# A change to a kernel

A Trainium2 kernel in raw Bass. Each change is traced through the code before it is run; then its result is given, and at the end why.

## The inputs

From the reference program:

~~~python
D_MODEL = 1024
BATCH = 1
SEQ = 256
DEPTH = 2
DEC_BATCH = 1
DEC_SEQ = 64
PAST_LEN = 128
CHUNK = 64
Q_BLOCK = 128
EPS = 1e-6
ROPE_THETA = 10000.0
H_A = 4
DK_A = 48
DV_A = 96
GATE_RANK = 16
GATE_TAU = 16.0
W_B = 256
CONV_W = 3
H_C = 4
D_C = 48
DV_C = 2 * D_C
MIX_WIDTH = H_A * DV_A + W_B + H_C * DV_C
IN_SIZES = (H_A * DK_A, H_A * DK_A, H_A * DV_A, GATE_RANK, H_A * DV_A,
            W_B, W_B, W_B, H_C * 2 * D_C, H_C * 2 * D_C, H_C * DV_C)
N_IN = sum(IN_SIZES)
D_FF = 2816
N_EXPERTS = 8
TOP_K = 2
D_FF_E = 3584
N_DENSE = (DEPTH + 1) // 2
N_MOE = DEPTH // 2
kernel_name = 'hymba_gla_conv_diffattn_streaming_step'
F32 = jnp.float32
_drawn_inputs = setup_inputs
def setup_inputs(seed: int = 0) -> dict:
    key = jax.random.key(seed)
    it = iter(list(jax.random.split(key, 32)))
    def nrm(shape, scale):
        return jax.random.normal(next(it), shape, F32) * scale
    def gain(shape):
        return 1.0 + 0.02 * jax.random.normal(next(it), shape, F32)
    return {
        'x_prompt': nrm((BATCH, SEQ, D_MODEL), 1.0),
        'x_sample': nrm((DEC_BATCH, DEC_SEQ, D_MODEL), 1.0),
        'state_gla': nrm((DEPTH, DEC_BATCH, H_A, DK_A, DV_A), 0.5),
        'state_conv': nrm((DEPTH, DEC_BATCH, CONV_W - 1, W_B), 1.0),
        'cache_k': nrm((DEPTH, DEC_BATCH, PAST_LEN, H_C, 2, D_C), 1.0),
        'cache_v': nrm((DEPTH, DEC_BATCH, PAST_LEN, H_C, DV_C), 1.0),
        'g_mix': gain((DEPTH, D_MODEL)),
        'w_in': nrm((DEPTH, D_MODEL, N_IN), D_MODEL ** -0.5),
        'w_g2': nrm((DEPTH, GATE_RANK, H_A * DK_A), GATE_RANK ** -0.5),
        'b_g2': nrm((DEPTH, H_A * DK_A), 0.1),
        'g_gla': gain((DEPTH, DV_A)),
        'w_conv': nrm((DEPTH, CONV_W, W_B), CONV_W ** -0.5),
        'g_q': gain((DEPTH, D_C)),
        'g_k': gain((DEPTH, D_C)),
        'lambda_q1': nrm((DEPTH, D_C), 0.1),
        'lambda_k1': nrm((DEPTH, D_C), 0.1),
        'lambda_q2': nrm((DEPTH, D_C), 0.1),
        'lambda_k2': nrm((DEPTH, D_C), 0.1),
        'g_sub': gain((DEPTH, DV_C)),
        'w_out': nrm((DEPTH, MIX_WIDTH, D_MODEL), MIX_WIDTH ** -0.5),
        'g_ffn': gain((DEPTH, D_MODEL)),
        'ffn_w_gate': nrm((N_DENSE, D_MODEL, D_FF), D_MODEL ** -0.5),
        'ffn_w_up': nrm((N_DENSE, D_MODEL, D_FF), D_MODEL ** -0.5),
        'ffn_w_down': nrm((N_DENSE, D_FF, D_MODEL), D_FF ** -0.5),
        'w_router': nrm((N_MOE, D_MODEL, N_EXPERTS), D_MODEL ** -0.5),
        'moe_w_gate': nrm((N_MOE, N_EXPERTS, D_MODEL, D_FF_E), D_MODEL ** -0.5),
        'moe_w_up': nrm((N_MOE, N_EXPERTS, D_MODEL, D_FF_E), D_MODEL ** -0.5),
        'moe_w_down': nrm((N_MOE, N_EXPERTS, D_FF_E, D_MODEL), D_FF_E ** -0.5),
    }
def setup_inputs(seed=0):
    import zlib
    import numpy as np
    out = dict(_drawn_inputs(seed))
    spreads = {}
    factors = {'g_gla': 8.863, 'g_sub': 4.133, 'g_ffn': 3.105}
    for name, (base, spread) in spreads.items():
        noise = np.random.default_rng([zlib.crc32(name.encode()), seed]).standard_normal(out[name].shape)
        drawn = base * np.exp(spread * noise) if base else spread * noise
        out[name] = jnp.asarray(drawn.astype(out[name].dtype))
    for name, factor in factors.items():
        out[name] = (out[name] * factor).astype(out[name].dtype)
    return out
~~~

## The kernel

This version passes the check below. Parts that the changes do not touch are left out, as marked.

~~~python
from contextlib import ExitStack
from itertools import zip_longest
import numpy as np
import concourse.bass as bass
from concourse import mybir
F32 = mybir.dt.float32
FR = mybir.dt.float32r
BF = mybir.dt.bfloat16
I32 = mybir.dt.int32
U32 = mybir.dt.uint32
ALU = mybir.AluOpType
ACT = mybir.ActivationFunctionType
AX_X = mybir.AxisListType.X
P = 128
D = 1024
KB = D // P
SEQ, DEC, PAST = 256, 64, 128
T = SEQ + DEC
TILES = [(0, 128), (128, 128), (256, 64)]
NT = len(TILES)
CH = 64
CHUNKS = [(0, 0), (0, 64), (1, 0), (1, 64), (2, 0)]
H = 4
DK = 48
DV = 96
HW = 64
GR = 16
DEPTH = 2
EPS = 1e-6
FF = 2816
FB = FF // P
NE = 8
FE = 3584
FC = FE // 512
FEB = FE // P
MAXB = 3
LAM0 = [0.8 - 0.6 * float(np.exp(-0.3 * l)) for l in range(DEPTH)]
SC = DK ** -0.5
QA, KA, VA, GA, RA = 0, 192, 384, 768, 784
BB, CB, HB = 1168, 1424, 1680
QC, KC, VC = 1936, 2320, 2704
CONST = {}
_at = 0
for _name, _w in [("ident", 128), ("tri", 128), ("ones", 128), ("scan", T), ("cc", NT * DK), ("ss", NT * DK),
                  ("tok", NT), ("iota8", 8), ("slot", MAXB * P), ("attm", H * CH), ("kpad", NT * 2), ("qpad", NT * 2), ("qscale", 1)]:
    CONST[_name] = (_at, _w)
    _at += _w
CONST_W = _at
CUT = KB * P
CR = 3
RING = 3
SLOT = 2 * CUT
HALF = FB // 2
UNITS = []
CUTS = []
def _unit(u, cuts):
    UNITS.append(u)
    for j, c in enumerate(cuts):
        CUTS.append((len(UNITS) - 1, j) + c)
for _l in range(DEPTH):
    for _n, _c in (("kc", KC), ("qc", QC)):
        _unit(("in", _l, _c, 256), [(_n, _l, 0), (_n, _l, 1)])
        _unit(("in", _l, _c + 256, 128), [(_n, _l, 2)])
    for _n, _c in (("qa", QA), ("ka", KA)):
        _unit(("in", _l, _c, 192), [(_n, _l, 0), (_n, _l, 1)])
    for _n, _c in (("vc", VC), ("va", VA)):
        _unit(("in", _l, _c, 256), [(_n, _l, 0), (_n, _l, 1)])
        _unit(("in", _l, _c + 256, 128), [(_n, _l, 2)])
    for _n, _c in (("bb", BB), ("cb", CB), ("hb", HB)):
        _unit(("in", _l, _c, 256), [(_n, _l, 0), (_n, _l, 1)])
    _unit(("in", _l, RA, 256), [("ra", _l, 0), ("ra", _l, 1)])
    _unit(("in", _l, RA + 256, 128), [("ra", _l, 2)])
    for _c in range(2):
        for _j in range(2):
            _unit(("wo", _l, _c, _j), [("wo", _l, _c, 2 * _j), ("wo", _l, _c, 2 * _j + 1)])
    if _l == 0:
        for _j in range(HALF):
            UNITS += [("g", _j), ("u", _j)]
            for _i in range(2):
                CUTS += [(len(UNITS) - 2, _i, "g", 2 * _j + _i), (len(UNITS) - 1, _i, "u", 2 * _j + _i)]
        for _c in range(2):
            for _j in range((HALF + 1) // 2):
                _unit(("d", _c, _j), [("d", _c, _m) for _m in range(2 * _j, min(2 * _j + 2, HALF))])
QN = {c[2:]: q for q, c in enumerate(CUTS)}
LAST_CUT = {c[0]: q for q, c in enumerate(CUTS)}
N_IN = 25
NWO = KB // 2
KC0 = [QN["kc", l, 0] for l in range(DEPTH)]
WO0 = [QN["wo", l, 0, 0] for l in range(DEPTH)]
G0 = QN["g", 0]
DN0 = QN["d", 0, 0]
WO_RING = "SSTDCCTO"
DN_RING = "SSODCCTT"
XT_RING = "CTCTSSOD"
def is_last_row_cut(c):
    return (c[2] == "wo" and c[5] == NWO - 1) or (c[2] == "d" and c[4] == HALF - 1)
ROW_CUTS = [q for q, c in enumerate(CUTS) if c[2] in ("wo", "d") and not is_last_row_cut(c)]
PIECE = 2048
UE = 3 * FC
NP = 2 * UE
PR = 7
SR = 3
assert 2 * NP % PR == 0 and 2 * NP % SR == 0 and PR * PIECE >= RING * SLOT
STRAIGHT = NE // 2 - 1
PSLOT = [6] + [(len(UNITS) + j) % RING for j in range(RING)] + [3, 4, 5]
AWAY = 100000.0
WIDE = FC // 2
GROUPS = [(8 * _g, 4, (2 * _g, 2 * _g + 1)) for _g in range(WIDE)] + [(8 * WIDE, 2, (FC - 1,))]
HT_AT = [_a + 2 * _n + 5 + _i for _a, _n, _ms in GROUPS[:-1] for _i in range(2)] + [4 * FC + 7]
SILU_AT = {_a + _n - 1 + SR: (_a + _n, _ms) for _a, _n, _ms in GROUPS}
GATED_AT = {_a + 2 * _n - 1 + SR: (_a + 2 * _n, _ms) for _a, _n, _ms in GROUPS}
def gate_up(q):
    a, n, ms = GROUPS[min(q // 8, WIDE)]
    up, s = divmod(q - a, n)
    return up, s, ms
X_AT = NP - 3
HEADS = NT * H
FILL = [("vc", 2), ("va", 0), ("va", 1), ("va", 2), ("bb", 0), ("bb", 1), ("cb", 0), ("cb", 1), ("hb", 0), ("hb", 1), ("ra", 0), ("ra", 1)]
Q_FILL = 12
# ... lines 120 to 124 left out
for _l in range(DEPTH):
    JOBS["C"] += [c[2:] for c in CUTS[KC0[_l]:KC0[_l] + N_IN]]
# ... lines 127 to 141 left out
    JOBS["O"] += [("oc", _l, t) for t in range(NT)]
    JOBS["D"] += [("ss", 2 * _l)] * _l + [("R", 2 * _l), ("gl", _l, 0), ("gl", _l, 1), ("att", _l, 0), ("att", _l, 1)]
    JOBS["D"] += [("U", _l, 0), ("U", _l, 1), ("oa", _l, 2), ("oa", _l, 0), ("oa", _l, 1), ("U", _l, 2)]
    for _o in range(KB):
        JOBS[WO_RING[_o]].append(("wo", _l, _o))
    if _l == 0:
        JOBS["D"] += [("ss", 1), ("R", 1)]
        for _f in range(FB):
            JOBS["C"].append(("g", _f))
            JOBS["T"].append(("u", _f))
        for _o in range(KB):
            JOBS[DN_RING[_o]].append(("dT", _o))
JOBS["S"] += [("xk", t, 0) for t in (0, 2, 1)]
JOBS["C"] += [("xk", t, 1) for t in range(NT)]
JOBS["D"] += [("lg",), ("lgr",), ("own",)]
JOBS["T"] += [("rk",), ("cnt",)]
class PsumRing:
    def __init__(self, banks, jobs, full, free):
        self.banks, self.full, self.free = banks, full, free
        self.n = {j: i for i, j in enumerate(jobs)}
        assert len(self.n) == len(jobs)
        self.count = len(jobs)
    def bank(self, job):
        return self.banks[self.n[job] % len(self.banks)]
    def begin(self, pe, job):
        n = self.n[job]
        if n >= len(self.banks):
            pe.wait_ge(self.free, n - len(self.banks) + 1)
        return self.bank(job)
    def filled(self, job):
        return self.n[job] + 1
    emptied = filled
class Steps:
    def __init__(self, eng, sem):
        self.eng, self.sem, self.n = eng, sem, 0
    def __call__(self, ins):
        self.wait(self.mark(ins))
    def mark(self, ins):
        ins.then_inc(self.sem, 1)
        self.n += 1
        return self.n
    def wait(self, n):
        self.eng.wait_ge(self.sem, n)
def build(nc, A, O):
    (y_p, y_s, k_p, v_p, gla_p, conv_p, k_s, v_s, gla_s, conv_s) = O
    hx = nc.dram_tensor("token_rows", (T, D), F32, kind="Internal").ap()
    table = nc.dram_tensor("slot_table", (P * MAXB * NE, 4), F32, kind="Internal").ap()
    with ExitStack() as ctx:
        def sb(name, shape, dt=F32, stack=ctx):
            return stack.enter_context(nc.sbuf_tensor(name, shape, dt))
        def sem(name):
            return ctx.enter_context(nc.semaphore(name))
        banks = [ctx.enter_context(nc.psum_tensor(f"bank{i}", [P, 512], F32)) for i in range(4)]
        score_banks = ctx.enter_context(nc.psum_tensor("bank45", [P, 2, 512], F32))
        banks += [score_banks[:, 0], score_banks[:, 1]]
        banks += [ctx.enter_context(nc.psum_tensor(f"bank{i}", [P, 512], F32)) for i in (6, 7)]
        scores_of = score_banks[:, :, 0:256]
        RC = PsumRing(banks[0:2], JOBS["C"], sem("C_full"), sem("C_free"))
        RT = PsumRing(banks[2:4], JOBS["T"], sem("T_full"), sem("T_free"))
        RS = PsumRing(banks[4:6], JOBS["S"], sem("S_full"), sem("S_free"))
        RO = PsumRing(banks[6:7], JOBS["O"], sem("O_full"), sem("O_free"))
        RD = PsumRing(banks[7:8], JOBS["D"], sem("D_full"), sem("D_free"))
        RING_OF = {"C": RC, "T": RT, "S": RS, "O": RO, "D": RD}
        layers = ExitStack()
        xT_lo = sb("xT_lo", [P, KB, T], FR, layers)
        Rb = sb("Rb", [P, T], F32, layers)
        layers.close()
# ... lines 209 to 216 stand in the diff
        fT = sb("fT", [P, 2, T], F32, mixed_)
        mixed_.close()
        sg = sb("sg", [P, 2, T], F32, before)
        before.close()
        raw = sb("raw", [P, PR * PIECE])
        const = sb("const_sb", [P, CONST_W])
        pcol = sb("pcol", [P, 60])
        bc = sb("bc", [P, 576])
        wga = sb("wga", [P, DEPTH, KB, GR])
        wg2 = sb("wg2", [HW, DEPTH, 2, P])
        wr = sb("wr", [P, KB, NE])
        small_ss = sb("small_ss", [P, 18 * DEPTH, 8])
        small_rs = sb("small_rs", [P, 18 * DEPTH, 8])
        var = sb("var", [P, DEPTH + 1, NT])
        rstd = sb("rstd", [P, DEPTH + 1, NT])
        half_neg = sb("half_neg", [P, 8])
        tri_bf = sb("tri_bf", [P, P], BF)
        ones_bf = sb("ones_bf", [P, P], BF)
        lamt = sb("lamt", [P, 2, DEPTH])
        neglam = sb("neglam", [P, DEPTH])
        def C(name, rows=P):
            a, w = CONST[name]
            return const[0:rows, a:a + w]
        ident = C("ident")
        cc = C("cc").rearrange("p (t d) -> p t d", t=NT)
        ssn = C("ss").rearrange("p (t d) -> p t d", t=NT)
        def gcol(norm):
            at = (norm % 2) * 16 + (norm // 2) * 8
            return pcol[:, at:at + 8]
        def wconv(l, j, b):
            at = 32 + l * 6 + j * 2 + b
            return pcol[:, at:at + 1]
        def bg2(l, pair):
            return pcol[:, 44 + 2 * l + pair:45 + 2 * l + pair]
        bq = bc[:, 0:192].rearrange("p (w l d) -> p w l d", w=2, l=DEPTH)
        bl = bc[:, 192:576].rearrange("p (v l d) -> p v l d", v=4, l=DEPTH)
        def ycol(w, l, k):
            at = 48 + 6 * w + 3 * l + k
            return pcol[:, at:at + 1]
        front = ExitStack()
        xhat = sb("xhat", [P, NT, D], F32, front)
        xR = sb("xR", [P, KB, T], F32, front)
        xT_hi = sb("xT_hi", [P, KB, T], FR, front)
        sqx = sb("sqx", [P, 2, T], F32, front)
        acc = sb("acc", [P, T], F32, front)
        diag = sqx[:, 0]
        R2 = acc
        up = sb("up", [P, 2, T + 4], F32, front)
        pkr = sb("pkr", [P, 8, HW], F32, front)
        pv = sb("pv", [P, H * DV], F32, front)
        att = sb("att", [P, NT, H, CH], F32, front)
        S = sb("S", [P, len(CHUNKS) + 1, 2, DV], F32, front)
        mix = ExitStack()
        def mb(name, shape, dt=F32):
            return sb(name, shape, dt, mix)
        y_rows = ExitStack()
        y_hi = sb("y_hi", [P, KB, T], FR, y_rows)
        y_rows.close()
        qkT = mb("qkT", [P, 2, H, T])
        qT, kT = qkT[:, 0], qkT[:, 1]
        va = mb("va", [P, NT, H * DV])
        vc = mb("vc", [P, NT, H * DV])
        cbs = mb("cbs", [P, 2, T])
        yb = cbs[:]
        y_rows = ExitStack()
        sb("below_y_lo", [P, 10 * T], F32, y_rows)
        y_lo = sb("y_lo", [P, KB, T], FR, y_rows)
        y_rows.close()
        gla = mb("gla", [P, 9, 2, T])
        qr, kr, cum, d1, z, e1, ed, eb, qb = [gla[:, i] for i in range(9)]
        eq, ek = z, e1
        glaf = gla[:].rearrange("p i r n -> p (i r n)")
        sraT = glaf[:, 0:3 * T].rearrange("p (k n) -> p k n", k=3)
        bbs = glaf[:, 4 * T:6 * T].rearrange("p (b n) -> p b n", b=2)
        yv = glaf[:, 6 * T:6 * T + 2 * (T + 2)].rearrange("p (b n) -> p b n", b=2)
# ... lines 292 to 319 left out
        hT_hi = sb("hT_hi", [P, FB, T], FR, ffn)
        hT_lo = sb("hT_lo", [P, FB, T], FR, ffn)
# ... lines 322 to 328 left out
        hmT_hi = sb("hmT_hi", [P, FEB, P], FR)
        ye = sb("ye", [P, D])
        hm = sb("hm", [P, 2, 512])
        split_hi = sb("split_hi", [P, SR, PIECE], FR)
        split_lo = sb("split_lo", [P, SR, PIECE], FR)
# ... lines 334 to 367 left out
        xgT_hi = sb("xgT_hi", [P, KB, P], FR)
        xgT_lo = sb("xgT_lo", [P, KB, P], FR)
        hs = sb("hs", [P, 2, 512])
        first_only = ExitStack()
        Gown = sb("Gown", [P, NT, P], F32, first_only)
        first_only.close()
        last_hot = sb("last_hot", [P, NT * P], FR)
        sb("below_hmT_lo", [P, 384])
        loop_only = ExitStack()
        hmT_lo = sb("hmT_lo", [P, FEB, P], FR, loop_only)
        loop_only.close()
        def raw_piece(i):
            s = PSLOT[i % PR]
            return raw[:, s * PIECE:(s + 1) * PIECE]
        ident_in, const_in, prow_in, brow_in, x_in, w_small = sem("ident_in"), sem("const_in"), sem("prow_in"), sem("brow_in"), sem("x_in"), sem("w_small")
        gains_in = sem("gains_in")
        wga_in, wr_ready = sem("wga_in"), sem("wr_ready")
        prow_zero, wg2_zero, pool_zero, warm_zero, x_squared = sem("prow_zero"), sem("wg2_zero"), sem("pool_zero"), sem("warm_zero"), sem("x_squared")
        past_in, hist_in, s0_in = sem("past_in"), sem("hist_in"), sem("s0_in")
        ring_full = [sem(f"ring_full{i}") for i in range(RING)]
        piece_full = [sem(f"piece_full{i}") for i in range(PR)]
        hi_ready, lo_ready, piece_used, th_ready = sem("hi_ready"), sem("lo_ready"), sem("piece_used"), sem("th_ready")
        cut_hi_ready, cut_lo_ready, cut_used, hT_ready = sem("cut_hi_ready"), sem("cut_lo_ready"), sem("cut_used"), sem("hT_ready")
        xhi_ready, xlo_ready = sem("xhi_ready"), sem("xlo_ready")
        sqx_ready, acc_ready, var_ready, rstd_ready, diag_ready = (
            sem("sqx_ready"), sem("acc_ready"), sem("var_ready"), sem("rstd_ready"), sem("diag_ready"))
        tail_summed = sem("tail_summed")
        gain_ready, tables_ready, lam_exp = sem("gain_ready"), sem("tables_ready"), sem("lam_exp")
        rows_sq, ss_ready, rs_ready = sem("rows_sq"), sem("ss_ready"), sem("rs_ready")
        sq_ready = sem("sq_ready")
        ln_ready, d_ready, exps_ready, gk_ready, qb_ready = sem("ln_ready"), sem("d_ready"), sem("exps_ready"), sem("gk_ready"), sem("qb_ready")
        qk_normed, rope_ready = sem("qk_normed"), sem("rope_ready")
        yb_ready, hist_ready = sem("yb_ready"), sem("hist_ready")
        y_normed, yc2_ready = sem("y_normed"), sem("yc2_ready")
        sra_ready, ya_gated, silu_ready, yhi_ready, ylo_ready = sem("sra_ready"), sem("ya_gated"), sem("silu_ready"), sem("yhi_ready"), sem("ylo_ready")
        nm_ready, ratio_ready, am_ready = sem("nm_ready"), sem("ratio_ready"), sem("am_ready")
        k_out, v_out, st_out, cv_out = sem("k_out"), sem("v_out"), sem("st_out"), sem("cv_out")
        hx_out, gate_in, gate_out, M_ready = sem("hx_out"), sem("gate_in"), sem("gate_out"), sem("M_ready")
        G_ready, own_ready, tags_ready, idx_ready, pairs_ready = sem("G_ready"), sem("own_ready"), sem("tags_ready"), sem("idx_ready"), sem("pairs_ready")
        table_zero, table_out, table_in = sem("table_zero"), sem("table_out"), sem("table_in")
        idc_ready, isc_ready, xg_in, rows_out, masks_ready, now_ready = sem("idc_ready"), sem("isc_ready"), sem("xg_in"), sem("rows_out"), sem("masks_ready"), sem("now_ready")
        g_free, u_free = sem("g_free"), sem("u_free")
        last_token_ready, last_hot_ready, last_hi, last_lo = sem("last_token_ready"), sem("last_hot_ready"), sem("last_hi"), sem("last_lo")
        left_done = sem("left_done")
        y_back, last_full, y_summed, y_out = sem("y_back"), sem("last_full"), sem("y_summed"), sem("y_out")
        t_full, t_free, y_free = sem("t_full"), sem("t_free"), sem("y_free")
        pe_step, dve_step, act_step, pool_step = sem("pe_step"), sem("dve_step"), sem("act_step"), sem("pool_step")
        NS = 12
        heads_order = [("oc", 0), ("oa", 2), ("oa", 0), ("oa", 1), ("oc", 1), ("oc", 2)]
        def rs_slot(l, what, t):
            if what in ("oa", "oc"):
                return NS * l + 6 + heads_order.index((what, t))
            return {"kc": NS * l, "qc": NS * l + 3, "end": NS * DEPTH}[what] + t
        def ss_count(l, what, t):
            return rs_slot(l, what, t) + 1
        def wait_cut_used(eng, q):
            c = CUTS[q]
            if c[2] in ("wo", "d"):
                if is_last_row_cut(c):
                    R, job = (RING_OF[WO_RING[4 * c[4] + 3]], ("wo", c[3], 4 * c[4] + 3)) if c[2] == "wo" else \
                        (RING_OF[DN_RING[4 * c[3] + 3]], ("dT", 4 * c[3] + 3))
                    eng.wait_ge(R.full, R.filled(job))
                else:
                    eng.wait_ge(cut_used, ROW_CUTS.index(q) + 1)
            else:
                R = RT if c[2] == "u" else RC
                eng.wait_ge(R.full, R.filled(c[2:]))
        def raw_cut(q):
# ... lines 436 to 449 stand in the diff
            R, job = [(RING_OF[XT_RING[o]], ("xt", o)), (RING_OF[WO_RING[o]], ("wo", 0, o)),
                      (RING_OF[DN_RING[o]], ("dT", o)), (RING_OF[WO_RING[o]], ("wo", 1, o))][i]
            return R, job
        def outputs_left(eng):
            eng.wait_ge(v_out, 16 * 2 * DEPTH)
            eng.wait_ge(st_out, 16 * 4 * DEPTH)
            eng.wait_ge(cv_out, 16 * 2 * DEPTH)
        HALVES = [slice(0, 512), slice(512, 1024)]
        last_y_hi = xgT_hi[:].rearrange("p k n -> p (k n)")
        last_y_lo = xgT_lo[:].rearrange("p k n -> p (k n)")
        def y_rows_of(t, c):
            return y_p[0, P * t:P * t + P, c] if t < 2 else y_s[0, :, c]
        block = ctx.enter_context(nc.Block())
        @block.sync
        def _(sp):
            def cols(w, a, n):
                return w[:, a:a + n].rearrange("(k p) n -> p k n", p=P)
            def source(u):
                kind = u[0]
                if kind in ("g", "u"):
                    return cols(A["ffn_w_gate" if kind == "g" else "ffn_w_up"][0], 256 * u[1], 256), (KB, 256)
                if kind == "d":
                    n = min(4, FB - 4 * u[2])
                    return A["ffn_w_down"][0, 512 * u[2]:512 * u[2] + P * n, 512 * u[1]:512 * u[1] + 512].rearrange("(b p) n -> p b n", p=P), (n, 512)
                if kind == "wo":
                    return A["w_out"][u[1], 512 * u[3]:512 * u[3] + 512, 512 * u[2]:512 * u[2] + 512].rearrange("(b p) n -> p b n", p=P), (4, 512)
                return cols(A["w_in"][u[1]], u[2], u[3]), (KB, u[3])
            sp.wait_ge(prow_zero, 1)
            sp.dma_start(prow[0:16, :], A["g_mix"].rearrange("l (k p) -> (l k) p", p=P)).then_inc(prow_in, 16)
            sp.dma_start(prow[16:32, :], A["g_ffn"].rearrange("l (k p) -> (l k) p", p=P)).then_inc(prow_in, 16)
            sp.dma_start(prow[32:44, :], A["w_conv"].rearrange("l j (b p) -> (l j b) p", p=P)).then_inc(prow_in, 16)
            sp.dma_start(prow[44:48, :].rearrange("r (h d) -> r h d", d=HW)[:, :, 0:DK],
                         A["b_g2"].rearrange("l (r h d) -> (l r) h d", r=2, h=2)).then_inc(prow_in, 16)
            def head_gains():
                for w, name in enumerate(("g_gla", "g_sub")):
                    for k, a, b, d in ((0, 0, 96, 0), (0, 96, 128, 0), (1, 0, 64, 32), (1, 64, 128, 0), (2, 0, 32, 64), (2, 32, 128, 0)):
                        for l in range(DEPTH):
                            r = 6 * w + 3 * l + k
                            sp.dma_start(prow2[r:r + 1, a:b], A[name][l:l + 1, d:d + b - a]).then_inc(gains_in, 16)
            for n, u in enumerate(UNITS):
                if n == 0:
                    sp.wait_ge(x_in, 32)
                    continue
                if n == RING:
                    head_gains()
                if n == 2:
                    sp.dma_start(const[:, P:CONST_W], A["const"][:, P:CONST_W]).then_inc(const_in, 16)
                    for l in range(DEPTH):
                        sp.dma_start(wga[:, l], A["w_in"][l, :, GA:GA + GR].rearrange("(k p) n -> p k n", p=P)).then_inc(wga_in, 16)
                src, (b, w) = source(u)
                if n >= RING:
                    sp.wait_ge(cut_lo_ready, LAST_CUT[n - RING] + 1)
                sp.dma_start(ring[:, n % RING, 0:b * w].rearrange("p (b n) -> p b n", b=b), src).then_inc(ring_full[n % RING], 16)
            wg_v = A["moe_w_gate"][0].rearrange("e (k p) n -> e p k n", p=P)
            wu_v = A["moe_w_up"][0].rearrange("e (k p) n -> e p k n", p=P)
            wd_v = A["moe_w_down"][0].rearrange("e (c p b) n -> e c p b n", b=4, p=P)
            def pair(e, first, begin=False):
                for i in range(2 * NP):
                    h, q = divmod(i, NP)
                    j, half = q // 2, q % 2
                    if begin and i < PR:
                        if i == 0:
                            sp.wait_ge(rope_ready, 6 * DEPTH)
                            sp.wait_ge(RT.full, RT.filled(("tok", "va", 1, 2)))
                        elif i <= RING:
                            sp.wait_ge(cut_lo_ready, LAST_CUT[len(UNITS) - RING + i - 1] + 1)
                        elif i == RING + 1:
# ... lines 517 to 547 left out
        def _(pool):
            step = Steps(pool, pool_step)
            nc.gpsimd.memset(half_neg[:], -0.5).then_inc(pool_zero, 1)
            def rsqrt(slot, rows, n, width):
                v, r = small_ss[0:rows, slot, 0:width], small_rs[0:rows, slot, 0:width]
                step(nc.gpsimd.tensor_scalar(v, v, 1.0 / n, EPS, ALU.mult, ALU.add))
                nc.gpsimd.tensor_tensor(r, v, half_neg[0:rows, 0:width], ALU.pow).then_inc(rs_ready, 1)
            def rsqrt_scores(slot, rows, t):
                v, r, e = small_ss[0:rows, slot, 0:H], small_rs[0:rows, slot, 0:H], sm0e[0:rows]
# ... lines 557 to 562 left out
            def scaled(slot, rows, groups, a, done):
                pool.wait_ge(rs_ready, slot + 1)
                a = a.rearrange("p (g d) -> p g d", g=groups)
                nc.gpsimd.tensor_tensor(a, a, small_rs[0:rows, slot, 0:groups].unsqueeze(2).to_broadcast([rows, groups, 384 // groups]),
# ... lines 567 to 637 left out
            for l in range(DEPTH):
# ... lines 639 to 650 left out
                for what, t in heads_order:
# ... lines 652 to 654 left out
                    slot = rs_slot(l, what, t)
                    if what == "oa":
                        pool.wait_ge(ss_ready, ss_count(l, what, t))
                        rsqrt(slot, rows, DV, H)
                        pool.wait_ge(RD.free, RD.emptied(("oa", l, t)))
                        scaled(slot, rows, H, Ya[0:rows, t], y_normed)
                    else:
                        rsqrt_scores(slot, rows, t)
                        if t < 2:
                            pool.wait_ge(RO.free, RO.emptied(("oc", l, t)))
                            scaled(slot, rows, H, Yc[0:rows, t], y_normed)
# ... lines 666 to 725 left out
        def _(act):
# ... lines 727 to 738 left out
            def hi(q):
                if q >= len(CUTS):
                    return
                u, j, kind = CUTS[q][0:3]
                if j == 0:
                    act.wait_ge(ring_full[u % RING], 16 * (u // RING + 1))
                if q >= CR:
                    wait_cut_used(act, q - CR)
                if kind in ("qa", "ka"):
                    out = split_cut(cut_hi, q)
                    if CUTS[q][2:] == ("qa", CUTS[q][3], 0):
                        act.wait_ge(wga_in, 16 * DEPTH)
                        nc.scalar.copy(out[:, :, DK:HW], wga[:, CUTS[q][3]])
                    nc.scalar.copy(by_pair(out)[:, :, :, 0:DK], raw_cut(q)).then_inc(cut_hi_ready, 1)
                else:
                    nc.scalar.copy(split_cut(cut_hi, q), raw_cut(q)).then_inc(cut_hi_ready, 1)
            def x_hi(i, o):
                R, job = norm_end(i, o)
                if i == 0:
                    act.wait_ge(R.full, R.filled(job))
                    nc.scalar.activation(xT_hi[:, o, :], R.bank(job)[:, 0:T], ACT.Copy, scale=gcol(i)[:, o:o + 1]).then_inc(xhi_ready, 1)
                    return
                act.wait_ge(R.free, R.emptied(job))
                nc.scalar.activation(xT_hi[:, o, :], xR[:, o, :], ACT.Copy, scale=gcol(i)[:, o:o + 1]).then_inc(xhi_ready, 1)
# ... lines 763 to 1028 left out
            act.wait_ge(RS.free, RS.emptied(("wo", 1, WO_RING.rindex("S"))))
# ... lines 1030 to 1035 left out
            act.wait_ge(RC.free, RC.emptied(("wo", 1, WO_RING.rindex("C"))))
# ... lines 1037 to 1112 left out
        def _(dve):
# ... lines 1114 to 1117 left out
            def lo(q):
                if q >= len(CUTS):
                    return
                kind, l = CUTS[q][2], CUTS[q][3]
                dve.wait_ge(cut_hi_ready, q + 1)
                if kind in ("qa", "ka"):
                    out, high = split_cut(cut_lo, q), split_cut(cut_hi, q).bitcast(F32)
                    if kind == "qa" and CUTS[q][4] == 0:
                        V.tensor_tensor(out[:, :, DK:HW], wga[:, l], high[:, :, DK:HW], ALU.subtract)
                    V.tensor_tensor(by_pair(out)[:, :, :, 0:DK], raw_cut(q), by_pair(high)[:, :, :, 0:DK], ALU.subtract).then_inc(cut_lo_ready, 1)
                else:
                    V.tensor_tensor(split_cut(cut_lo, q), raw_cut(q), split_cut(cut_hi, q).bitcast(F32), ALU.subtract).then_inc(cut_lo_ready, 1)
# ... lines 1130 to 1137 left out
            def x_lo(i, o):
                dve.wait_ge(xhi_ready, KB * i + o + 1)
                R, job = norm_end(i, o)
                V.scalar_tensor_tensor(out=xT_lo[:, o, :], in0=xR[:, o, :] if i else R.bank(job)[:, 0:T], scalar=gcol(i)[:, o:o + 1],
                                       in1=xT_hi[:, o, :].bitcast(F32), op0=ALU.mult, op1=ALU.subtract).then_inc(xlo_ready, 1)
# ... lines 1143 to 1568 left out
            for t, (t0, rows) in enumerate(TILES):
                last = V.tensor_scalar(Gown[0:rows, t], C("slot", rows)[:, 0:P], rankm[0:rows, t, 0:1], None, ALU.is_equal)
# ... lines 1571 to 1604 left out
            dve.wait_ge(RT.free, RT.emptied(("cnt",)))
            for b in range(1, MAXB):
                step(V.tensor_scalar(cntm[0:1, b:b + 1], cntm[0:1, 0:1], float(P * b), float(NE // 2), ALU.is_gt, ALU.mult))
            step(V.tensor_tensor(cntm[0:1, 3:4], cntm[0:1, 1:2], cntm[0:1, 2:3], ALU.add))
            step(V.tensor_copy(npair[0:1, 1:2], cntm[0:1, 3:4]))
            V.tensor_scalar(npair[0:1, 0:1], cntm[0:1, 3:4], float(NE // 2), None, ALU.add).then_inc(pairs_ready, 1)
            def places():
                dve.wait_ge(table_in, 16)
                token = slots[:, :, 0]
                n = MAXB * NE
                step(V.tensor_scalar(away[:], token, 1.0, AWAY, ALU.is_lt, ALU.mult))
                step(V.scalar_tensor_tensor(out=spot[:], in0=token, scalar=-1.0, in1=away[:], op0=ALU.add, op1=ALU.add))
                V.tensor_copy(idx[:, 0:n], spot[:])
                step(V.tensor_copy(idx_p[:], spot[:]))
                step(V.tensor_scalar(away[:], token, float(SEQ + 1), AWAY, ALU.is_lt, ALU.mult))
                step(V.scalar_tensor_tensor(out=spot[:], in0=token, scalar=-float(SEQ + 1), in1=away[:], op0=ALU.add, op1=ALU.add))
                V.tensor_copy(idx_s[:], spot[:]).then_inc(idx_ready, 1)
            def own_weights():
                dve.wait_ge(RD.full, RD.filled(("own",)))
                V.tensor_copy(now_w[:, 0], RD.bank(("own",))[:, 0:2]).then_inc(now_ready, 1)
            dve.nop().then_inc(u_free, 1)
            def experts(count, ip, done):
                for i in range(done, count * NP):
                    h, q = divmod(i, NP)
                    if done and i == SR + 2:
                        own_weights()
                    if done and i == 8 + NE:
                        places()
                    dve.wait_ge(hi_ready, ip * (2 * NP) + (i + 1))
                    piece_lo(i)
                    if q in GATED_AT:
                        used, ms = GATED_AT[q]
                        dve.wait_ge(piece_used, ip * (2 * NP) + (NP * h + used + SR))
                        for j in ms:
                            m = FC * h + j
                            dve.wait_ge(g_free, ip * (2 * FC) + (m + 2))
                            dve.wait_ge(t_full, ip * 18 + (2 + 9 * h + max(j - 1, 0)))
                            V.scalar_tensor_tensor(out=hm[:, m % 2, :], in0=banks[2 + m % 2][:], scalar=now_w[:, h % 2, 0:1], in1=hs[:, m % 2, :],
                                                   op0=ALU.mult, op1=ALU.mult).then_inc(u_free, 1)
                    if q in HT_AT:
                        j = HT_AT.index(q)
                        n = 2 + 9 * h + j
                        dve.wait_ge(th_ready, ip * 18 + (n + 1))
                        V.tensor_tensor(hmT_lo[:, 4 * j:4 * j + 4, :].rearrange("p b n -> p (b n)"), tb[n % 2][:],
                                        hmT_hi[:, 4 * j:4 * j + 4, :].rearrange("p b n -> p (b n)").bitcast(F32), ALU.subtract).then_inc(t_free, 1)
                    if q == X_AT:
                        xg_lo(9 * h + 9, ip * 18)
            experts(2 * STRAIGHT, 0, SR)
            dve.wait_ge(pairs_ready, 1)
            pairs = dve.value_load(npair[0:1, 0:1], min_val=NE // 2, max_val=NE // 2 * MAXB)
            with dve.Fori(STRAIGHT, pairs) as ip:
                experts(2, ip, 0)
            dve.wait_ge(last_token_ready, 1)
            V.tensor_scalar(last_hot[:, 0:T], C("slot")[:, 1:T + 1], last_token, None, ALU.is_equal).then_inc(last_hot_ready, 1)
            for half, c in enumerate(HALVES):
                dve.wait_ge(last_hi, half + 1)
                V.scalar_tensor_tensor(out=last_y_lo[:, c], in0=banks[6 + half][:], scalar=now_w[:, 1, 1:2], in1=last_y_hi[:, c].bitcast(F32),
                                       op0=ALU.mult, op1=ALU.subtract).then_inc(last_lo, 1)
            dve.wait_ge(y_back, 32)
            for half, c in enumerate(HALVES):
                for t, (t0, rows) in enumerate(TILES[0:NT - half]):
                    dve.wait_ge(last_full, NT * half + t + 1)
                    V.tensor_tensor(x[0:rows, t, c], x[0:rows, t, c], banks[NT * half + t][0:rows, :], ALU.add).then_inc(y_summed, 1)
        @block.tensor
        def _(pe):
            TE = nc.tensor
            step = Steps(pe, pe_step)
            def mm(out, lhsT, rhs, start, stop):
# ... lines 1673 to 1680 stand in the diff
            def features(R, job, norm=None, between=None):
                q = QN[job]
                pe.wait_ge(cut_lo_ready, q + 1)
                b = R.begin(pe, job)[:, 0:T]
                for k in range(KB):
                    if k == KB // 2 and between is not None:
# ... lines 1687 to 1693 stand in the diff
                    w = rings[4 * c + o]
# ... lines 1695 to 1701 stand in the diff
                pe.wait_ge(cut_lo_ready, q + 1)
                if last_cut:
                    for o in range(4):
                        for i in range(2):
                            one(i, o, False)
                else:
                    for i in range(2):
                        for o in range(4):
                            last = one(i, o, i0 + i == 0)
                        if i == 0 and between is not None:
                            between()
                    last.then_inc(cut_used, 1)
            def square_sums(i):
                b = RD.begin(pe, ("ss", i))
                pe.wait_ge(acc_ready, KB * i)
                for t, (t0, rows) in enumerate(TILES):
                    last = mm(b[0:rows, t:t + 1], acc[:, t0:t0 + rows], C("ones")[:, 0:1], True, True)
                last.then_inc(RD.full, 1)
            def spread_rstd(i):
                b = RD.begin(pe, ("R", i))
                pe.wait_ge(diag_ready, i + 1)
                for t, (t0, rows) in enumerate(TILES):
                    last = mm(b[:, t0:t0 + rows], C("ones", rows), diag[0:rows, t0:t0 + rows], True, True)
                last.then_inc(RD.full, 1)
            def warm_up(count):
                for _ in range(count):
                    mm(RD.bank(("xt", KB - 1))[:], warm[:, 0:P], warm[:], True, True)
            pe.wait_ge(warm_zero, 1)
            warm_up(20)
            pe.wait_ge(ident_in, 16)
            pe.wait_ge(prow_in, 64)
            tr(RT.begin(pe, ("par",))[:, 0:48], prow, 48).then_inc(RT.full, 1)
            pe.wait_ge(x_in, 32)
            for k in range(KB):
                R, job = norm_end(0, k)
                b = R.begin(pe, job)
                for t, (t0, rows) in enumerate(TILES):
                    last = tr(b[:, t0:t0 + rows], xhat[0:rows, t, P * k:P * k + P], rows)
                last.then_inc(R.full, 1)
            for l in range(DEPTH):
                through = [("kc", l, c) for c in range(3)] + [("qc", l, c) for c in range(3)] + \
                    [("vc", l, c) for c in range(3)] + [("va", l, c) for c in range(3)]
                def rows_T(name, c):
                    job = (name, l, c)
                    pe.wait_ge(RC.free, RC.emptied(job))
                    b = RT.begin(pe, ("tok",) + job)
                    for t, (t0, rows) in enumerate(TILES):
                        last = tr(b[0:rows, P * t:P * t + P], fT[:, through.index(job) % 2, t0:t0 + rows], P)
                    last.then_inc(RT.full, 1)
                def heads_T(job, t, src):
                    rows = TILES[t][1]
                    b = RT.begin(pe, job)
                    for h in range(H):
                        last = tr(b[:, 128 * h:128 * h + rows], src[0:rows, 2 * h:2 * h + 2, :].rearrange("p c d -> p (c d)"), rows)
                    last.then_inc(RT.full, 1)
                def gate_logits(r):
                    pe.wait_ge(RC.free, RC.emptied(("qa", l, 0)))
                    mm(RD.begin(pe, ("gl", l, r))[:, 0:T], wg2[:, l, r, :], qr[0:HW, 0, :], True, True).then_inc(RD.full, 1)
                features(RC, ("kc", l, 0), 2 * l)
                features(RC, ("kc", l, 1))
                if l == 0:
                    pe.wait_ge(const_in, 16)
                    pe.wait_ge(brow_in, 16 * 6)
                    for i in range(2):
                        mm(RT.begin(pe, ("bcast", i))[:, 0:288], C("ones", 1), brow[0:1, 288 * i:288 * i + 288], True, True).then_inc(RT.full, 1)
                rows_T("kc", 0)
                features(RC, ("kc", l, 2), None, (lambda: square_sums(2 * l)) if l else None)
# ... lines 1769 to 1853 left out
                def recurrent(t, across):
# ... lines 1855 to 1859 left out
                    for c in range(rows // CH):
                        p0, a = CH * c, t0 + CH * c
                        before = 5 if t == 2 else 2 * t + c - 1
# ... lines 1863 to 1865 left out
                        if before >= 0:
                            for h in range(H):
                                r, q0 = h // 2, HW * (h % 2)
                                if across == (q0 != p0):
                                    work.append((b[p0:p0 + CH, DV * h:DV * h + DV], qb[q0:q0 + DK, r, a:a + CH], S[q0:q0 + DK, before, r, :]))
                        turns.append([(m, not across and i == 0, i == len(work) - 1 and across == (before >= 0)) for i, m in enumerate(work)])
# ... lines 1872 to 1972 left out
                def wo_cut(c, m, between=None):
                    rows_cut(WO0[l] + NWO * c + m, WO_RING, [("wo", l, o) for o in range(KB)], c, 2 * m, m == NWO - 1,
# ... lines 1975 to 2178 left out
def _constants():
# ... lines 2180 to 2198 left out
    at("slot")[:] = np.arange(MAXB * P)
# ... lines 2200 to 2217 left out
~~~

## The check

Each version is built for the chip and then run in the instruction-level simulator with its race detector on. The run must end, and the outputs must be finite and agree with the reference within bounds. A version can fail by a data race, a semaphore race, a deadlock, NaN or inf, wrong values, a read of memory that it has not written, or a refusal by the build. The simulator fills memory that was never written with NaN and refuses most reads of bytes that still belong to an earlier tile.

## Change 1, to the kernel above

~~~diff
--- before.py
+++ after.py
@@ -209,8 +209,8 @@
         x = sb("x", [P, NT, D])
         before = ExitStack()
         ring = sb("ring", [P, RING, SLOT], F32, before)
-        cut_hi = sb("cut_hi", [P, CR, CUT], FR, before)
-        cut_lo = sb("cut_lo", [P, CR, CUT], FR, before)
+        cut = sb("cut", [P, CR, KB, 2, P], FR, before)
+        cut_hi, cut_lo = cut[:, :, :, 0, :], cut[:, :, :, 1, :]
         CG = sb("CG", [P, DEPTH, 2, NT, DK], F32, before)
         SG = sb("SG", [P, DEPTH, 2, NT, DK], F32, before)
         mixed_ = ExitStack()
@@ -436,14 +436,14 @@
             u, j, kind = CUTS[q][0:3]
             slot = ring[:, u % RING, :]
             if kind in ("wo", "d"):
-                return slot[:, CUT * j:CUT * j + CUT].rearrange("p (k n) -> p k n", k=2)
+                return slot[:, CUT * j:CUT * j + CUT].rearrange("p (b n) -> p b n", b=KB)
             n = 256 if kind in ("g", "u") else UNITS[u][3]
             w = slot[:, 0:KB * n].rearrange("p (k n) -> p k n", k=KB)
             if kind in ("qa", "ka"):
                 return w[:, :, 96 * j:96 * j + 96].rearrange("p k (h d) -> p k h d", h=2)
             return w[:, :, P * j:P * j + P]
         def split_cut(part, q):
-            return part[:, q % CR, :].rearrange("p (k n) -> p k n", k=2 if CUTS[q][2] in ("wo", "d") else KB)
+            return part[:, q % CR]
         def by_pair(a):
             return a.rearrange("p k (h c) -> p k h c", h=2)
         def norm_end(i, o):
@@ -1673,8 +1673,8 @@
                 return TE.matmul(out, lhsT, rhs, start=start, stop=stop)
             def tr(out, in_, rows):
                 return TE.transpose(out, in_, ident[0:rows, 0:rows])
-            def three(q, out, k, a, hi, lo, start, stop):
-                w_hi, w_lo = split_cut(cut_hi, q)[:, k, a:a + P], split_cut(cut_lo, q)[:, k, a:a + P]
+            def three(q, out, b, hi, lo, start, stop):
+                w_hi, w_lo = split_cut(cut_hi, q)[:, b, :], split_cut(cut_lo, q)[:, b, :]
                 mm(out, w_hi, hi, start, False)
                 mm(out, w_hi, lo, False, False)
                 return mm(out, w_lo, hi, False, stop)
@@ -1687,7 +1687,7 @@
                         between()
                     if norm is not None:
                         pe.wait_ge(xlo_ready, KB * norm + k + 1)
-                    last = three(q, b, k, 0, xT_hi[:, k, :], xT_lo[:, k, :], k == 0, k == KB - 1)
+                    last = three(q, b, k, xT_hi[:, k, :], xT_lo[:, k, :], k == 0, k == KB - 1)
                 last.then_inc(R.full, 1)
             def rows_cut(q, rings, jobs, c, i0, last_cut, hi, lo, low_ready, between=None):
                 def one(i, o, start):
@@ -1695,7 +1695,7 @@
                     R, job = RING_OF[w], jobs[4 * c + o]
                     b = R.begin(pe, job) if start else R.bank(job)
                     low_ready(i0 + i)
-                    last = three(q, b[:, 0:T], i, P * o, hi(i0 + i), lo(i0 + i), start, last_cut and i == 1)
+                    last = three(q, b[:, 0:T], 4 * i + o, hi(i0 + i), lo(i0 + i), start, last_cut and i == 1)
                     if last_cut and i == 1:
                         last.then_inc(R.full, 1)
                     return last
~~~

### Trace

1. The diff, hunk by hunk.
- Allocation: `cut_hi` and `cut_lo`, each `[P, CR, CUT]`, become one `cut` of `[P, CR, KB, 2, P]` in FR. `cut_hi` and `cut_lo` are now views with index 0 or 1 in dim 3.
- `raw_cut`: the wo and d view of a slot changes from 2 blocks of 512 to 8 blocks of 128.
- `split_cut`: returns `part[:, q % CR]`, of shape `[P, 8, 128]`, for every kind.
- `three`: the pair (k, a) becomes one block index b.
- `features`: passes k as the block.
- `rows_cut`: passes `4 * i + o`.
- No semaphore, bank or wait is altered in the printed lines.

2. Space and the addresses that follow. Before: 2 × 3 × 1024 × 4 = 24576 bytes. After: 3 × 8 × 2 × 128 × 4 = 24576 bytes. `CG`, `SG`, `fT` and `sg` keep their offsets, and the total does not move.

3. Indices in a wo or d cut. Old `three` read `[:, k, a:a+P]` of `(k n)` with n = 512 and a = 128·o, at element 512·i + 128·o. New block 4·i + o of width 128 starts at 128·(4i + o) = 512·i + 128·o in raw order.
- First trip, i = 0, o = 0: block 0.
- Middle, i = 0, o = 3: element 384, block 3.
- Last, i = 1, o = 3: element 896, block 7.

`raw_cut` puts raw element 128·b + n into block b, and `split_cut` stores block b as block b. The weights that reach PE are the same. The last d unit has `n = min(4, 22 - 20)` = 2 blocks of 512, so 1024 elements and one cut with j = 0. It stays inside the slot.

4. Indices in a column cut. `w[:, :, P*j:P*j+P]` is `[P, 8, 128]`, as is the destination. `features` reads block k for k = 0..7. In its call `three(q, b, k, ...)`, b is the bank slice and lands in parameter `out`; k lands in parameter `b`. The order is right, and `xT_hi[:, k, :]` and `xT_lo[:, k, :]` follow as hi and lo.

5. qa and ka cuts. `by_pair` splits `[P, 8, 128]` into `[P, 8, 2, 64]`, and `[..., 0:DK]` gives 8 × 2 × 48 with steps 256, 64, 1. The old steps were 128, 64, 1, where the first two dims could merge; now they cannot. Is that too many dims for VectorE? The Trainium skill gives the tensor_tensor layout as three 3-D patterns, with partitions carried separately in the channel count. Three free dims fit. The raw operand already had steps 192, 48, 1 with the same shape. The wga copy writes `out[:, :, 48:64]`, `[P, 8, 16]`, which equals `wga[:, l]`.

6. Are the pad columns of qa and ka ever unwritten? Cuts 0 to 5 are kc and qc, which fill all 8 × 128 elements of hi and lo in buffers 0, 1, 2 twice. The first qa cut is q = 6, buffer 0. Its columns 48:64 come from wga, and 112:128 hold cut 3's values. That is logically the same element as in the old layout, since each buffer kept its 8 × 128 order. No NaN enters.

7. Operand legality. A PE weight is `cut[:, s, b, 0 or 1, :]`, 128 contiguous FR elements starting at a multiple of 512 bytes within `cut`. ACT writes `[256, 8], [1, 128]`, and DVE reads hi through `.bitcast(F32)`, which keeps the element size at 4 bytes. Step 256 is small, and dim 0 steps one row. All are SBUF operands at partition 0, so no quadrant differs.

8. Ordering on one buffer, now that hi and lo lie interleaved. ACT `hi(q)` runs `wait_cut_used(act, q - CR)` before writing. DVE `lo(q)` waits `cut_hi_ready` ≥ q + 1. PE waits `cut_lo_ready` ≥ q + 1. For q = 3, ACT waits until cut 0 is used (RC full for kc 0). DVE then writes lo in buffer 0, and PE reads after that. So ACT, DVE, PE take turns on a buffer, and the next ACT turn starts after PE. Even if a checker compared enclosing ranges rather than strips, the accesses of different engines to one 2048-element buffer are a chain. Different buffers do not overlap: buffer s spans 2048·s to 2048·s + 2047.

9. Two cuts at once: ACT may write q + 1 in another buffer while PE reads q; ranges are disjoint. The ring slot is released at `cut_lo_ready` of the unit's last cut, after DVE's read of raw; ACT's raw read precedes it by `cut_hi_ready`. Neither release moved.

10. The overlay with `raw`. `raw` covers 7 × 2048 elements from the ring's start. Slots 0–2 are the ring. Old slot 3 held hi buffers 0 and 1, slot 4 hi buffer 2 and lo buffer 0, slot 5 lo buffers 1 and 2. New slots 3, 4, 5 are buffers 0, 1, 2 whole. There are 99 + 33 = 132 cuts, so the last three are q = 129, 130, 131 in buffers 0, 1, 2. The pieces i = 4, 5, 6 load slots 3, 4, 5, and their waits start at `elif i == RING + 1:`, whose body is left out.

11. Could those waits be too weak for the new split? Any set sufficient before had to do the following:
- Slot 3 waited for PE's hi reads of cut 130.
- Slot 4 waited for PE's hi reads of cut 131.
- Slot 5 waited for its lo reads of 131, the final matmuls.

The new needs are cuts 129, 130 and 131 in full. MATMULs start and complete in program order by the Trainium skill. So hi reads of 130 come after all of 129, and hi reads of 131 after all of 130. The last matmul of 131 is the `w_lo` one from `three`, after every hi read of it. The weight loads belong to those matmuls, and the printed signals sit on matmuls. DVE and ACT finished with each cut before PE began it. Each new need is no later than the old one.

12. Remaining users. `three` is called in `features` and `rows_cut`, both updated; `split_cut` in `hi`, `lo` and `three`. Whether an omitted line names `cut_hi`, `cut_lo` or the old `three` cannot be seen, and nothing printed points to one. `piece_lo` takes `split_hi` and `split_lo`, by the printed names a separate pair.

13. Weighing. Data placement, shapes, byte total and ordering all carry over. The riskiest new access is the piece DMA into slots 3–5 over buffers that now hold both halves. It is closed by the matmul order ending in `return mm(out, w_lo, hi, False, stop)`. The next is the three-dim strided qa and ka subtract, which fits the 3-D pattern. The forecast is that the version passes, with a small remainder for lines left out.

Verdict before the run: it passes the check (chance of passing: 90 in 100).

### Result

The version passed the check. It also gave the right result on a Trainium2 chip.

## Why change 1 passed

A near version failed with a data race:

~~~text
RaceCondition: Single-core race (core 0)
READ(cut_lo) without proper synchronization with prior op WRITE(raw) that updates piece_full0 to 16, but this READ only waited on piece_full0 >= 0. The prior op is SDMA packets on HWDGE queue of SP (qSPDynamicHW) engines 0,1,2,3,4,5,6,7,8,9,10,11,12,13,14,15 (#102 on engine 0).
Prior Instruction I-227 :  SP DMACopy wait:S[T_full]>=93 out=[dt.float32@raw_set+12288:[[14336, 128], [1024, 2], [1, 1024]]] in=[dt.float32@moe_w_gate_set:[[3584, 128], [458752, 2], [1, 1024]]] queue=qSPDynamicHW mode=Copy oob_is_err=True cce_op=AluOpType.bypass single_packet=False ant_dge_precooked=True  update:S[piece_full0]+=16
[cut]
~~~

From that version to this one (the hunks that bear on the fault; 5 others are left out):

~~~diff
--- before.py
+++ after.py
@@ -48,5 +48,4 @@
 CONST_W = _at
 CUT = KB * P
-CUT_W = P + 8
 CR = 3
 RING = 3
@@ -211,6 +210,6 @@
         before = ExitStack()
         ring = sb("ring", [P, RING, SLOT], F32, before)
-        cut_hi = sb("cut_hi", [P, CR, KB * CUT_W], FR, before)
-        cut_lo = sb("cut_lo", [P, CR, KB * CUT_W], FR, before)
+        cut = sb("cut", [P, CR, KB, 2, P], FR, before)
+        cut_hi, cut_lo = cut[:, :, :, 0, :], cut[:, :, :, 1, :]
         CG = sb("CG", [P, DEPTH, 2, NT, DK], F32, before)
         SG = sb("SG", [P, DEPTH, 2, NT, DK], F32, before)
@@ -221,5 +220,4 @@
         before.close()
         raw = sb("raw", [P, PR * PIECE])
-        sb("beyond_raw", [P, 384])
         const = sb("const_sb", [P, CONST_W])
         pcol = sb("pcol", [P, 60])
~~~

The tightest place is the byte range under `raw`. `raw` starts at the ring's start. `ring` takes elements 0 to 6143, and `cut` adds 3 × 8 × 2 × 128 = 6144, so it ends at 12288. That is exactly where slot 6 begins. `PSLOT = [6] + ...` sends piece 0 there, and its waits are only `sp.wait_ge(rope_ready, 6 * DEPTH)` and `sp.wait_ge(RT.full, RT.filled(("tok", "va", 1, 2)))`. Neither covers the cut buffers, which layer 1 still uses afterwards. `cut = sb("cut", [P, CR, KB, 2, P], FR, before)` keeps the old total.

The near version had `CUT_W = P + 8`, so each buffer took 8 × 136 = 1088 elements and the two halves 6528, which is 384 more. Its `cut_lo` ran from 9408 to 12671; buffer 2 (11584 to 12671) reached into slot 6. The message shows this: `WRITE(raw)` at `raw_set+12288`, waiting `S[T_full]>=93`, against a `READ(cut_lo)`. The read is likely of buffer 2, the only one past 12288. The added `beyond_raw` of 384 gave room but no ordering.

The deciding rule comes from the code: an overlaid piece may touch only bytes its waits release.

The trace in hindsight. The deciding step is step 2: the total stays 24576 bytes and the offsets of `CG`, `SG`, `fT` and `sg` hold, so the cut buffers end before slot 6. Step 10 maps slots 3 to 5 rightly, but slot 6 and piece 0's weak waits, where the near version broke, get no line. Step 13 names slots 3 to 5 as riskiest instead.

The counts recompute: 33 + 66 + 33 = 132 cuts, the last three in buffers 0, 1 and 2.

Steps 10 and 11 rest on left-out waits for pieces 4 to 6, and step 12 on unseen users of the names. The pass shows that no such wait or user broke in the simulator; the chip's right result agrees.

To carry over. When buffers that share bytes with a later tile are resized or regrouped, find the element where they end and compare it with each overlaid slot and the waits of the DMA that fills it. An equal total keeps that end in place, though a regrouping inside it still needs the last reader of each slot checked, as step 11 does. A small padding can push a buffer into a slot released earlier.
